# A change to a kernel

A Trainium2 kernel in Tile for eight cores. Each change is traced through the code before it is run; then its result is given, and at the end why.

## The inputs

From the reference program:

~~~python
D_MODEL = 1024
BATCH = 1
SEQ = 2048
DEPTH = 1
D_MIX = D_MODEL
D_LRU = D_MIX // 2
LRU_HEADS = 8
LRU_HEAD_DIM = D_LRU // LRU_HEADS
LRU_CONV = 4
LRU_C = 8.0
D_POOL = D_MIX - D_LRU
POOL_WINDOWS = (2, 4, 8, 16)
POOL_GROUPS = len(POOL_WINDOWS)
POOL_GROUP_DIM = D_POOL // POOL_GROUPS
D_IN = 2 * D_LRU + D_POOL
D_FF = 3 * D_MODEL
FFN_CONV = 3
D_PLE = 256
EPS = 1e-6
kernel_name = 'hybrid_rglru_pool_block'
_drawn_inputs = setup_float32
def setup_float32(seed: int = 0) -> dict:
    key = jax.random.key(0)
    ks = jax.random.split(key, 26)
    f32 = jnp.float32
    def nrm(k, shape, fan_in):
        return jax.random.normal(k, shape, f32) * (fan_in ** -0.5)
    def gain(k, shape):
        return 1.0 + 0.05 * jax.random.normal(k, shape, f32)
    def small(k, shape):
        return 0.02 * jax.random.normal(k, shape, f32)
    a_target = jax.random.uniform(ks[9], (DEPTH, D_LRU), f32, 0.9, 0.999)
    base = a_target ** (1.0 / LRU_C)
    lam = jnp.log(base) - jnp.log1p(-base)
    return {
        'x': jax.random.normal(ks[0], (BATCH, SEQ, D_MODEL), f32),
        'p': jax.random.normal(ks[1], (DEPTH, BATCH, SEQ, D_PLE), f32),
        'g_mix': gain(ks[2], (DEPTH, D_MODEL)),
        'w_in': nrm(ks[3], (DEPTH, D_MODEL, D_IN), D_MODEL),
        'w_conv_lru': nrm(ks[4], (DEPTH, LRU_CONV, D_LRU), LRU_CONV),
        'b_conv_lru': small(ks[5], (DEPTH, D_LRU)),
        'w_a': nrm(ks[6], (DEPTH, LRU_HEADS, LRU_HEAD_DIM, LRU_HEAD_DIM), LRU_HEAD_DIM),
        'b_a': small(ks[7], (DEPTH, D_LRU)),
        'w_x': nrm(ks[8], (DEPTH, LRU_HEADS, LRU_HEAD_DIM, LRU_HEAD_DIM), LRU_HEAD_DIM),
        'b_x': small(ks[10], (DEPTH, D_LRU)),
        'lam': lam,
        'w_pool': nrm(ks[11], (DEPTH, POOL_GROUPS, POOL_GROUP_DIM, POOL_GROUP_DIM), POOL_GROUP_DIM),
        'b_pool': small(ks[12], (DEPTH, D_POOL)),
        'pool_scale': gain(ks[13], (DEPTH, D_POOL)),
        'w_out': nrm(ks[14], (DEPTH, D_MIX, D_MODEL), D_MIX),
        'g_ffn': gain(ks[15], (DEPTH, D_MODEL)),
        'w_up': nrm(ks[16], (DEPTH, D_MODEL, 2 * D_FF), D_MODEL),
        'w_conv_ffn': nrm(ks[17], (DEPTH, FFN_CONV, 2 * D_FF), FFN_CONV),
        'b_conv_ffn': small(ks[18], (DEPTH, 2 * D_FF)),
        'w_down': nrm(ks[19], (DEPTH, D_FF, D_MODEL), D_FF),
        'g_ple': gain(ks[20], (DEPTH, D_MODEL)),
        'w_ple_gate': nrm(ks[21], (DEPTH, D_MODEL, D_MODEL), D_MODEL),
        'b_ple_gate': small(ks[22], (DEPTH, D_MODEL)),
        'w_ple_proj': nrm(ks[23], (DEPTH, D_PLE, D_MODEL), D_PLE),
        'g_final': gain(ks[24], (D_MODEL,)),
    }
def setup_float32(seed=0):
    import zlib
    import numpy as np
    out = dict(_drawn_inputs(seed))
    spreads = {}
    factors = {'b_a': 36.713,
     'b_x': 28.019,
     'b_pool': 4.837,
     'b_conv_ffn': 4.577,
     'g_ple': 8.0,
     'b_ple_gate': 47.963}
    for name, (base, spread) in spreads.items():
        noise = np.random.default_rng([zlib.crc32(name.encode()), seed]).standard_normal(out[name].shape)
        drawn = base * np.exp(spread * noise) if base else spread * noise
        out[name] = __import__('jax').numpy.asarray(drawn.astype(out[name].dtype))
    for name, factor in factors.items():
        out[name] = (out[name] * factor).astype(out[name].dtype)
    return out
def setup_inputs():
    return {k: jnp.asarray(v).astype(jnp.bfloat16) for k, v in setup_float32(0).items()}
~~~

## The kernel

This version passes the check below. Lines that stand in the diff are not repeated here, as marked.

~~~python
from contextlib import ExitStack
import numpy as np
from concourse import bass, mybir
from concourse.libnrt import (PhysicalAddress, get_dma_mask_from_physical,
                              logical_to_physical_core_id)
from concourse.masks import make_identity
AF = mybir.ActivationFunctionType
ALU = mybir.AluOpType
F32 = mybir.dt.float32
BF16 = mybir.dt.bfloat16
ET = mybir.EngineType
ALL = ("core_a", "core_b", "hbm")
P = 128
D = 1024
T = 256
HF = 2
J = T + HF
HX = 18
NX = T + HX
W = 512
KD = D // P
FF = 3072
NP = FF // P
EPS = 1e-6
GROUPS = [list(range(8))]
WINDOWS = (2, 4, 8, 16)
def input_shard_spec():
    return {"p": (None, None, ALL, None)}
def _core_tables():
    t = np.zeros((8, 64 + 64 + 80), np.float32)
    for c in range(8):
        t[c, 0] = 1.0 if c > 0 else 0.0
        m = np.array([1.0 if r < c else 0.0 for r in range(8)], np.float32)
        t[c, 8:40] = np.tile(m, 4)
        t[c, 40:72] = np.tile(1.0 - m, 4)
        for g, w in enumerate(WINDOWS):
            for j in range(HX):
                tok = c * T - HF + j
                t[c, 80 + g * HX + j] = w / min(max(tok, 0) + 1, w)
    return t
def kernel(tc, ins, outs):
    nc = tc.nc
    out = outs[0]
    x = ins["x"]
    act = nc.scalar.activation
    dve = nc.vector
    pool = nc.gpsimd
    mm = nc.tensor.matmul
    pid = nc.sync.partition_id()
    tab_np = _core_tables()
    NT = tab_np.shape[1]
    tab_d = nc.inline_tensor(tab_np, name="core_tab")
    with ExitStack() as es:
        cst = es.enter_context(tc.sbuf_pool(name="cst", bufs=1))
# ... lines 55 to 65 stand in the diff
            for h in range(parts):
                nc.sync.dma_start(
                    out=t[:, :, h * n:(h + 1) * n],
                    in_=src2d[:, c * W + h * n:c * W + (h + 1) * n].rearrange("(k p) f -> p k f", p=P))
            return t
        xo = cst.tile([P, 2, D], BF16, name="xo")
        xh = cst.tile([P, D], BF16, name="xh")
        tab = cst.tile([P, NT], F32, name="tab")
        wab = cst.tile([P, 2, 4, P], BF16, name="wab")
# ... lines 75 to 86 stand in the diff
        nc.sync.dma_start(out=xh[:HX], in_=x[0, bass.ds(hoff, HX), :])
        w_in = ins["w_in"][0]
        w_lru = wchunk(w_in, 0, "w_lru", 2)
        nc.sync.dma_start(
            out=tab[:], in_=tab_d[bass.ds(pid, 1), :].partition_broadcast(P))
        def rows_of(eng, names, t):
            r, at = 0, {}
            for k in names:
                ap = ins[k][0]
                ap = ap.rearrange("k c -> (k c)") if len(ap.shape) == 2 else ap
                m = ap.shape[0] // P
                eng.dma_start(out=t[r:r + m, :], in_=ap.rearrange("(r c) -> r c", c=P))
                at[k] = r
                r += m
            return at, r
        atA, nA = rows_of(nc.scalar, ("g_mix", "w_conv_lru", "b_conv_lru", "b_a", "b_x", "lam"), stA)
        for q, nm in enumerate(("w_a", "w_x")):
            wv = ins[nm][0].rearrange("(c two) i j -> two i c j", two=2)
            for h in range(2):
# ... lines 106 to 121 stand in the diff
        nc.sync.dma_start(out=wpool[:], in_=ins["w_pool"][0].rearrange("g c d -> c g d"))
        w_gt = wchunk(w_in, 1, "w_gt")
        w_out = [wchunk(ins["w_out"][0], c, f"w_out{c}") for c in (0, 1)]
        stf = cst.tile([96, 2, P], BF16, name="stf")
        wcf = ins["w_conv_ffn"][0].rearrange("k (r c) -> (k r) c", c=P)
        nc.sync.dma_start(out=stf[0:96, 0, :], in_=wcf[0:96])
        nc.sync.dma_start(out=stf[0:48, 1, :], in_=wcf[96:144])
        nc.sync.dma_start(out=stf[48:96, 1, :], in_=ins["b_conv_ffn"][0].rearrange("(r c) -> r c", c=P))
# ... lines 130 to 139 stand in the diff
        stat = cst.tile([P, 8], F32, name="stat")
        junk = mx.tile([P, D], BF16, name="junk")
        junk2 = mx.tile([P, D], BF16, name="junk2", tag="j2")
        act(junk[:], xo[:, 0, :], AF.Square, scale=1.0 / 32, accum_out=stat[:, 0:1])
        dve.scalar_tensor_tensor(junk2[:], xo[:, 1, :], 1.0 / D, xo[:, 1, :], ALU.mult, ALU.mult,
                                 accum_out=stat[:, 1:2])
        act(junk[:, :W], xh[:, :W], AF.Square, scale=1.0 / 32, accum_out=stat[:, 2:3])
        dve.scalar_tensor_tensor(junk2[:, W:], xh[:, W:], 1.0 / D, xh[:, W:], ALU.mult, ALU.mult,
                                 accum_out=stat[:, 3:4])
        dgr = mx.tile([P, 3, P], BF16, name="dgr")
        pool.tensor_scalar(stat[:, 4:6], stat[:, 0:2], EPS, 1.0, ALU.add, ALU.mult)
        pool.tensor_tensor(stat[:, 4:6], stat[:, 4:6], mhalf[:], ALU.pow)
        pool.tensor_scalar(stat[:, 6:7], stat[:, 2:3], stat[:, 3:4], EPS, ALU.add, ALU.add)
        pool.tensor_tensor(stat[:, 6:7], stat[:, 6:7], mhalf[:, 0:1], ALU.pow)
        colA = transpose_cols(stA[:], P, "colA")
        def ca_(nm, i=0, n=1):
            return colA[:, atA[nm] + i:atA[nm] + i + n]
        for a in range(2):
# ... lines 158 to 191 stand in the diff
        for c_ in (11, 9, 7, 5, 3):
            soft.append(lambda c_=c_: dve.scalar_tensor_tensor(q, q, 1.0 / c_, s2, ALU.add, ALU.mult))
# ... lines 194 to 214 stand in the diff
        vs = mx.tile([P, 4], F32, name="vs")
        av = mx.tile([P, 4, J], F32, name="av")
        a2 = mx.tile([P, 4, J], F32, name="a2")
        tt = mx.tile([P, 4, J], F32, name="tt", tag="tt")
        hh = mx.tile([P, 4, J], F32, name="hh")
        pp = mx.tile([P, 4, J], F32, name="pp")
# ... lines 221 to 257 stand in the diff
            sl = slice(2 * pr, 2 * pr + 2)
            pool.tensor_tensor(l1[:, sl, 1:], zp[:, sl, 1:], zp[:, sl, :NZ - 1], ALU.add)
# ... lines 260 to 289 stand in the diff
        dve.scalar_tensor_tensor(pr_(a2, 1), pr_(a2, 1), 1.0, pr_(tt, 1), ALU.add, ALU.mult)
        dve.tensor_tensor(vs[:], vs[:], vv[:, :, T], ALU.subtract)
        dve.tensor_tensor(vs[:], vs[:], vv[:, :, T + 1], ALU.subtract)
        for g, w in enumerate(WINDOWS):
            pool.tensor_scalar(wpa[:, 0, g, :], wpool[:, g, :], 1.0 / w, 1.0, ALU.mult, ALU.mult)
            pool.tensor_scalar(wpa[:, 1, g, :], wpool[:, g, :], -1.0, 1.0, ALU.mult, ALU.mult)
        pool_sums(0)
# ... lines 297 to 306 stand in the diff
            if pr == 0:
                p_scan(0)
            dve.tensor_tensor(gx(pr), pr_(a2, pr), gx(pr), ALU.mult)
# ... lines 310 to 329 stand in the diff
        def cb_(nm, i=0, n=1):
            return colB[:, atB[nm] + i:atB[nm] + i + n]
        bps = sm[:, 12, :]
# ... lines 333 to 340 stand in the diff
        l4 = mx.tile([P, NS], F32, name="l4")
        sbc = mx.tile([P, 4, HX], BF16, name="sbc")
        pool.tensor_tensor(l3[:, :, 7:], l2[:, 1:3, 7:NS], l2[:, 1:3, 3:NS - 4], ALU.add)
# ... lines 344 to 366 stand in the diff
            dve.tensor_tensor(pp[:, c, :], pp[:, c, :], gg[:, c, :], ALU.mult)
            pool.tensor_tensor(hh[:, c, :], hh[:, c, :], gg[:, c, :], ALU.mult)
        ca = mx.tile([P, 4, 8], F32, name="ca")
        ch = mx.tile([P, 4, 8], F32, name="ch")
        co = mx.tile([P, 4, 8], F32, name="co")
        ev = every[:].rearrange("p r (c t) -> p t c r", t=2)
        flat = lambda t: t.rearrange("p c r -> p (c r)")
        mk = tab[:, 8:40].rearrange("p (c r) -> p c r", r=8)
        dve.tensor_tensor(ca[:], ev[:, 0], mk, ALU.mult)
        dve.tensor_tensor(ch[:], ev[:, 1], mk, ALU.mult)
        dve.tensor_tensor(flat(ca[:]), flat(ca[:]), tab[:, 40:72], ALU.add)
        dve.memset(ca[:, :, 0:1], 0.0)
        dve.tensor_tensor_scan(flat(co[:]), flat(ca[:]), flat(ch[:]), 0.0, ALU.mult, ALU.add)
# ... lines 380 to 391 stand in the diff
        sq = mx.tile([P, KD, J], BF16, name="sq", tag="dgc")
        hps = []
        def wo(d, k):
            return w_out[d // 4][:, k, (d % 4) * P:(d % 4 + 1) * P]
        for d in range(KD):
            hp = bank("hp")
            hps.append(hp)
            sl = slice(d * P, (d + 1) * P)
            for k in range(4):
                mm(hp[:, :J], wo(d, 4 + k), yT[:, 4 + k, :], start=(k == 0), stop=False,
                   skip_group_check=True)
            mm(hp[:, 0:HF], xh[:, sl], ident[:, HX - HF:HX], start=False, stop=False,
               skip_group_check=True)
            for a in range(2):
                mm(hp[:, HF + a * P:HF + (a + 1) * P], xo[:, a, sl], ident[:], start=False, stop=False,
                   skip_group_check=True)
        for k in range(2):
            for d in range(KD):
                mm(hps[d][:, :J], wo(d, k), yT[:, k, :], start=False, stop=False, skip_group_check=True)
        for d in range(KD):
            hp = hps[d]
# ... lines 413 to 436 stand in the diff
        def fbias(i):
            return cf1[:, 48 + i:49 + i]
        mxs.close()
        fp = es.enter_context(tc.sbuf_pool(name="fp", bufs=1, reuse_waits="tile"))
        hF = fp.tile([P, NP, T], BF16, name="hF")
        w_up, w_down = ins["w_up"][0], ins["w_down"][0]
        bg_bc = cst.tile([P, D], BF16, name="bg_bc")
        gf_bc = cst.tile([P, D], BF16, name="gf_bc")
        acc = {}
        for a in range(2):
            acc[a] = [bank("acc"), bank("acc")]
            for d in range(KD):
# ... lines 449 to 454 stand in the diff
        wdn, wple, og = [], [], []
        pT = fp.tile([P, 2, T], BF16, name="pT")
        proj = cst.tile([P, 2, D], BF16, name="proj")
        def proj_part(j):
            if j == 0:
                ptb = bank("ptb", BF16)
                for k in range(2):
                    for a in range(2):
                        nc.tensor.transpose(ptb[:, k * T + a * P:k * T + (a + 1) * P],
                                            ptok[:, a, k * P:(k + 1) * P], ident[:])
                dve.tensor_copy(pT[:].rearrange("p k t -> p (k t)"), ptb[:, :2 * T])
                return
            a, n = (j - 1) // 2, (j - 1) % 2
            pj = bank("pj")
            for k in range(2):
                mm(pj[:], pT[:, k, a * P:(a + 1) * P], wproj[:, k, n * W:(n + 1) * W],
                   start=(k == 0), stop=(k == 1))
            act(proj[:, a, n * W:(n + 1) * W], pj[:], AF.Identity, scale=0.5)
        LAG = 2
        for i in range(NP):
            if i % 4 == 0:
# ... lines 476 to 481 stand in the diff
                if i == 0:
                    nc.sync.dma_start(out=ptok[:], in_=ins["p"][0, 0].rearrange("(a q) c -> q a c", q=P))
                    nc.sync.dma_start(out=wproj[:], in_=ins["w_ple_proj"][0].rearrange("(k q) f -> q k f", q=P))
            cs = slice((i % 4) * P, (i % 4 + 1) * P)
            tl = []
            for half, w in enumerate((wg, wv_)):
                u = bank("u")
                for k in range(KD):
                    mm(u[:, :J], w[:, k, cs], vT[:, k, :], start=(k == 0), stop=(k == KD - 1))
                ti = half * NP + i
                t = fp.tile([P, T], F32, name="t", tag=f"t{half}", bufs=3)
                act(t[:], u[:, 2:2 + T], AF.Identity, scale=tap(2, ti), bias=fbias(ti))
                for k in (1, 0):
                    dve.scalar_tensor_tensor(t[:], u[:, k:k + T], tap(k, ti), t[:], ALU.mult, ALU.add)
                tl.append(t)
            act(tl[0][:], tl[0][:], AF.Gelu_apprx_tanh)
            dve.tensor_tensor(hF[:, i, :], tl[0][:], tl[1][:], ALU.mult)
            if i >= LAG:
                for n in range(2):
                    down(0, i - LAG, n * W, W)
            if i >= 8 and i % 3 == 2 and (i - 8) // 3 < 5:
                proj_part((i - 8) // 3)
        for c in range(2):
            wple.append(wchunk(ins["w_ple_gate"][0], c, f"wple{c}"))
        nc.sync.dma_start(out=bg_bc[:], in_=ins["b_ple_gate"][0:1, :].partition_broadcast(P))
        nc.sync.dma_start(out=gf_bc[:], in_=ins["g_final"][None, :].partition_broadcast(P))
        for k in range(KD):
            for c in range(2):
                pool.tensor_scalar(wple[c][:, k, :], wple[c][:, k, :], cb_("g_ple", k), 1.0, ALU.mult, ALU.mult)
        for s_ in range(4):
            og.append(wp.tile([P, KD, W], BF16, name=f"og{s_}", tag="w"))
        st2 = fp.tile([P, 2, 16], F32, name="st2")
        ple = {}
        def norm_col(a, src, dst):
            lo, n = src
            t = st2[:, a, 14:15]
            dve.tensor_scalar(t, st2[:, a, lo:lo + 1], st2[:, a, lo + 1:lo + 2], EPS, ALU.add, ALU.add)
            for j in range(2, n):
                dve.tensor_tensor(t, t, st2[:, a, lo + j:lo + j + 1], ALU.add)
            pool.tensor_tensor(st2[:, a, dst:dst + 1], t, mhalf[:, 0:1], ALU.pow)
        def ple_part(a, j, lo, n):
            if a not in ple:
                hb = fp.tile([P, D], BF16, name="hb", tag="hb", bufs=2)
                jk = fp.tile([P, W], BF16, name="jk", tag="jk", bufs=2)
                qT = fp.tile([P, D], BF16, name="qT", tag="qT", bufs=2)
                ple[a] = hb, jk, qT, bank("qps", BF16)
            hb, jk, qT, qps = ple[a]
            src = acc[a][lo // W][:, lo % W:lo % W + n]
            dve.tensor_copy(hb[:, lo:lo + n], src)
            act(jk[:, :n], src, AF.Square, scale=1.0 / 32, accum_out=st2[:, a, j:j + 1])
        def ple_tr(a, lo, n):
            hb, jk, qT, qps = ple[a]
            for k in range(lo // P, (lo + n) // P):
                nc.tensor.transpose(qps[:, k * P:(k + 1) * P], hb[:, k * P:(k + 1) * P], ident[:])
            dve.tensor_copy(qT[:, lo:lo + n], qps[:, lo:lo + n])
        def ple_mm(a, ks):
            hb, jk, qT, qps = ple[a]
            if 0 in ks:
                ple[a, "gp"] = [bank("gp"), bank("gp")]
            gp = ple[a, "gp"]
            for n in range(2):
                for k in ks:
                    mm(gp[n][:], qT[:, k * P:(k + 1) * P], wple[n][:, k, :],
                       start=(k == 0), stop=(k == KD - 1))
        def ple_out(a, width, cc):
            hb, jk, qT, qps = ple[a]
            gp = ple[a, "gp"]
            nsub = D // width
            for j in range(nsub):
                lo = j * width
                ns = slice(lo, lo + width)
                lg = fp.tile([P, W], F32, name="lg", tag="lg", bufs=2)
                lt = fp.tile([P, W], BF16, name="lt", tag="lt", bufs=2)
                h2 = acc[a][lo // W][:, lo % W:lo % W + width]
                dve.scalar_tensor_tensor(lg[:, :width], gp[lo // W][:, lo % W:lo % W + width],
                                         st2[:, a, 4:5], bg_bc[:, ns], ALU.mult, ALU.add)
                act(lt[:, :width], lg[:, :width], AF.Tanh, scale=0.5)
                dve.scalar_tensor_tensor(lt[:, :width], lt[:, :width], 1.0, proj[:, a, ns], ALU.add, ALU.mult)
                mm(h2, ident[:], lt[:, :width], start=False, stop=True, skip_group_check=True)
                act(jk[:, :width], h2, AF.Square, scale=1.0 / 32, accum_out=st2[:, a, 5 + j:6 + j])
            norm_col(a, (5, nsub), 10)
            r = st2[:, a, 10:11]
            fo = [fp.tile([P, W], BF16, name="fo", tag="fo", bufs=4) for _ in range(2)]
            dve.scalar_tensor_tensor(fo[0][:], acc[a][0][:], r, gf_bc[:, :W], ALU.mult, ALU.mult)
            gather(a, 0, fo[0], cc)
            fs = fp.tile([P, W], BF16, name="fs", tag="fs", bufs=1)
            act(fs[:], acc[a][1][:], AF.Identity, scale=r)
            dve.tensor_tensor(fo[1][:], fs[:], gf_bc[:, W:], ALU.mult)
            gather(a, 1, fo[1], cc)
        def gather(a, n, fo, cc):
            s_ = 2 * a + n
            dst = og[s_]
            for arm in tc.SwitchCoreId([ET.Pool], n=128):
                r = arm.logical % 8
                phys = [logical_to_physical_core_id(arm.logical - r + q_, arm.node_id_4, trn_type="TRN2")
                        for q_ in range(8)]
                pa = PhysicalAddress.from_phys(phys[0], node_id=arm.node_id_4)
                cc.remote_dma(dst[:, r, :], fo[:], remote_sem=cc.sems[s_],
                              dma_engine_mask=get_dma_mask_from_physical(phys[r], phys[0]),
                              pid=pa.pnc, routing_id=pa.rid)
                if r == 0:
                    total = sum(get_dma_mask_from_physical(f, phys[0]).bit_count() for f in phys)
                    cc.wait_inc(cc.sems[s_], total, acquire=[dst[:]])
            view = out[0].rearrange("(r a p) f -> a p r f", r=8, a=2)[a][:, :, n * W:(n + 1) * W]
            with tc.If(pid == 0):
                nc.sync.dma_start(out=view, in_=dst[:])
        with tc.collective(replica_groups=GROUPS, shared_outs=[t[:] for t in og], sems=4) as cc:
            for i in range(NP - LAG, NP):
                for n in range(2):
                    down(0, i, n * W, W)
            for n in range(2):
                ple_part(0, n, n * W, W)
            norm_col(0, (0, 2), 4)
            for i in range(8):
                down(1, i, 0, W)
            ple_tr(0, 0, D)
            for i in range(8, NP):
                down(1, i, 0, W)
            ple_mm(0, range(KD))
            ple_part(1, 0, 0, W)
            for i in range(NP):
                down(1, i, W, 256)
            ple_out(0, W, cc)
            ple_tr(1, 0, W)
            ple_part(1, 1, W, 256)
            for i in range(12):
                down(1, i, W + 256, 256)
            ple_tr(1, W, 256)
            for i in range(12, NP):
                down(1, i, W + 256, 256)
            ple_part(1, 2, W + 256, 256)
            ple_mm(1, range(6))
            ple_tr(1, W + 256, 256)
            ple_mm(1, range(6, KD))
            norm_col(1, (0, 3), 4)
            ple_out(1, 256, cc)
~~~

## The check

Each version is built for the chip and then run in the instruction-level simulator with its race detector on. The run must end, and the outputs must be finite and agree with the reference within bounds. A version can fail by a data race, a semaphore race, a deadlock, NaN or inf, wrong values, a read of memory that it has not written, or a refusal by the build. The simulator fills memory that was never written with NaN and refuses most reads of bytes that still belong to an earlier tile. Tile gives a tile its slot at its first write; tiles of one tag take their slots in the order in which the code first writes them, while other ready work may be reordered; a deadlock over slots is found when the kernel is built.

## Change 1, to the kernel above

~~~diff
--- before.py
+++ after.py
@@ -55,11 +55,11 @@
         wp = es.enter_context(tc.sbuf_pool(name="wp", bufs=7))
         wd = es.enter_context(tc.sbuf_pool(name="wd", bufs=6))
         es.enter_context(tc.manual_schedule(engines={ET.PE}))
+        ps = es.enter_context(tc.psum_pool(name="ps", bufs=8))
         front = ExitStack()
-        psa = front.enter_context(tc.psum_pool(name="psa", bufs=4))
-        front.enter_context(tc.manual_schedule(engines={ET.Activation, ET.DVE, ET.Pool}))
-        def bank2(name, dt=F32):
-            return psa.tile([P, 2, W if dt == F32 else 2 * W], dt, name=name, tag="bk2")
+        front.enter_context(tc.manual_schedule(engines={ET.Activation, ET.DVE, ET.Pool, ET.SP}))
+        def bank(name, dt=F32):
+            return ps.tile([P, W if dt == F32 else 2 * W], dt, name=name, tag="bk")
         def wchunk(src2d, c, name, parts=1):
             t = wp.tile([P, KD, W], BF16, name=name, tag="w")
             n = W // parts
@@ -75,12 +75,19 @@
         stA = cst.tile([P, P], BF16, name="stA")
         stB = cst.tile([P, P], BF16, name="stB")
         warm = cst.tile([P, W], BF16, name="warm")
+        eps = cst.tile([P, 1], F32, name="eps")
+        dve.memset(eps[:], EPS)
+        dum = cst.tile([P, 1], F32, name="dum")
+        act(dum[:], eps[:], AF.Exp)
         dve.memset(warm[:], 0.0)
         dve.memset(stA[:], 0.0)
         dve.memset(xh[:], 0.0)
         dve.memset(wab[:], 0.0)
         ident = cst.tile([P, P], BF16, name="ident")
         make_identity(nc, ident[:])
+        every = cst.tile([P, 8, 8], F32, name="every")
+        exch = ExitStack()
+        xcc = exch.enter_context(tc.collective(replica_groups=GROUPS, shared_outs=[every[:]], sems=1))
         for a in range(2):
             nc.sync.dma_start(out=xo[:, a, :], in_=x[0, bass.ds(pid * T + a * P, P), :])
         hoff = (pid + 7) % 8 * T + (T - HX)
@@ -106,16 +113,11 @@
                 pool.dma_start(out=wab[h * 64:(h + 1) * 64, q, :, h * 64:(h + 1) * 64], in_=wv[h])
         mhalf = cst.tile([P, 2], F32, name="mhalf")
         dve.memset(mhalf[:], -0.5)
-        eps = cst.tile([P, 1], F32, name="eps")
-        dve.memset(eps[:], EPS)
-        dum = cst.tile([P, 1], F32, name="dum")
         mean1 = cst.tile([P, P], BF16, name="mean1")
         dve.memset(mean1[:], 1.0 / D)
-        hid = cst.tile([P, P], BF16, name="hid")
-        dve.tensor_scalar(hid[:], ident[:], 0.5, None, ALU.mult)
-        wps = bank2("wps")
+        wps = bank("wps")
         for i in range(17):
-            mm(wps[:, 0, :], warm[:, :P], warm[:], start=True, stop=True)
+            mm(wps[:], warm[:, :P], warm[:], start=True, stop=True)
         w_pl = wchunk(w_in, 2, "w_pl")
         atB, nB = rows_of(nc.sync, ("b_pool", "pool_scale", "g_ffn", "g_ple"), stB)
         wpool = cst.tile([P, 4, P], BF16, name="wpool")
@@ -130,10 +132,10 @@
         ptok = cst.tile([P, 2, 256], BF16, name="ptok")
         wproj = cst.tile([P, 2, D], BF16, name="wproj")
         def transpose_cols(src, n, name):
-            pst = bank2("pst", BF16)
-            nc.tensor.transpose(pst[:, 0, :n], src, ident[:n, :n])
+            pst = bank("pst", BF16)
+            nc.tensor.transpose(pst[:, :n], src, ident[:n, :n])
             t = cst.tile([P, n], F32, name=name)
-            dve.tensor_copy(t[:], pst[:, 0, :n])
+            dve.tensor_copy(t[:], pst[:, :n])
             return t
         mxs = ExitStack()
         mx = mxs.enter_context(tc.sbuf_pool(name="mx", bufs=1))
@@ -158,34 +160,25 @@
             dve.tensor_scalar(dgr[:, a, :], ident[:], stat[:, 4 + a:5 + a], None, ALU.mult)
         dve.tensor_scalar(dgr[:, 2, :HX], ident[:, :HX], stat[:, 6:7], tab[:, 0:1], ALU.mult, ALU.mult)
         uT = mx.tile([P, KD, NX], BF16, name="uT", tag="uT")
-        for kk in range(KD // 2):
-            pt_ = bank2("ptr")
-            for h in range(2):
-                k = 2 * kk + h
-                sl = slice(k * P, (k + 1) * P)
-                mm(pt_[:, h, HX:HX + P], xo[:, 0, sl], dgr[:, 0, :], start=True, stop=True,
-                   skip_group_check=True)
-                mm(pt_[:, h, HX + P:NX], xo[:, 1, sl], dgr[:, 1, :], start=False, stop=True,
-                   skip_group_check=True)
-                mm(pt_[:, h, 0:HX], xh[:, sl], dgr[:, 2, :HX], start=False, stop=True,
-                   skip_group_check=True)
-            act(uT[:, 2 * kk, :], pt_[:, 0, :NX], AF.Identity, scale=ca_("g_mix", 2 * kk))
-            dve.tensor_scalar(uT[:, 2 * kk + 1, :], pt_[:, 1, :NX], ca_("g_mix", 2 * kk + 1), None, ALU.mult)
-        dgc = mx.tile([P, 4, 4, P], BF16, name="dgc", tag="dgc")
-        diag = [(lambda c=c, k=k: dve.tensor_scalar(
-            dgc[:, k, c, :], ident[:], ca_("w_conv_lru", 4 * k + c), 0.5, ALU.mult, ALU.mult))
-            for c in range(4) for k in range(4)]
+        for k in range(KD):
+            pt_ = bank("ptr")
+            sl = slice(k * P, (k + 1) * P)
+            mm(pt_[:, HX:HX + P], xo[:, 0, sl], dgr[:, 0, :], start=True, stop=True, skip_group_check=True)
+            mm(pt_[:, HX + P:NX], xo[:, 1, sl], dgr[:, 1, :], start=False, stop=True, skip_group_check=True)
+            mm(pt_[:, 0:HX], xh[:, sl], dgr[:, 2, :HX], start=False, stop=True, skip_group_check=True)
+            if k % 2:
+                dve.tensor_scalar(uT[:, k, :], pt_[:, :NX], ca_("g_mix", k), None, ALU.mult)
+            else:
+                act(uT[:, k, :], pt_[:, :NX], AF.Identity, scale=ca_("g_mix", k))
+        half = cst.tile([P, 28], F32, name="half")
+        pool.tensor_scalar(half[:], colA[:, atA["w_conv_lru"]:atA["w_conv_lru"] + 28], 0.5, 1.0, ALU.mult, ALU.mult)
+        def hc(nm, i):
+            o = atA[nm] - atA["w_conv_lru"] + i
+            return half[:, o:o + 1]
         sm = cst.tile([P, 24, 4], F32, name="sm")
         lam = ca_("lam", 0, 4)
         neg, ab, e, d2, s, s2, q, sp, s4 = (sm[:, i, :] for i in range(9))
-        soft = [lambda: dve.tensor_scalar(neg, lam, -1.0, None, ALU.mult),
-                lambda: dve.tensor_tensor(ab, lam, neg, ALU.max),
-                lambda: (act(e, ab, AF.Exp, scale=-1.0),
-                         dve.tensor_scalar(sp, neg, 0.0, None, ALU.max)),
-                lambda: None,
-                lambda: None,
-                lambda: dve.tensor_scalar(d2, e, 2.0, None, ALU.add),
-                lambda: dve.reciprocal(d2, d2),
+        soft = [lambda: dve.reciprocal(d2, d2),
                 lambda: dve.tensor_tensor(s, e, d2, ALU.mult),
                 lambda: dve.tensor_tensor(s2, s, s, ALU.mult),
                 lambda: dve.tensor_scalar(q, s2, 1.0 / 13, None, ALU.mult)]
@@ -194,21 +187,22 @@
         soft += [lambda: dve.scalar_tensor_tensor(q, q, 1.0, s, ALU.add, ALU.mult),
                  lambda: dve.scalar_tensor_tensor(sp, q, 2.0, sp, ALU.mult, ALU.add),
                  lambda: dve.tensor_scalar(s4, sp, 4.0, None, ALU.mult)]
-        for i in range(max(len(diag), len(soft))):
-            if i < len(diag):
-                diag[i]()
-            if i < len(soft):
-                soft[i]()
-        def bias_rows(dst, row):
-            mm(dst, stA[:], hid[:, row:row + 1].to_broadcast([P, J]), start=False, stop=True)
-        def inproj(z, w, c, lo):
+        soft = iter(soft)
+        pool.tensor_scalar(neg, lam, -1.0, 1.0, ALU.mult, ALU.mult)
+        act(ab, lam, AF.Abs)
+        act(e, ab, AF.Exp, scale=-1.0)
+        pool.tensor_scalar(sp, neg, 0.0, 1.0, ALU.max, ALU.mult)
+        pool.tensor_scalar(d2, e, 2.0, 1.0, ALU.add, ALU.mult)
+        def inproj(w, c, lo, name):
+            z = bank(name)
             for k in range(KD):
-                mm(z[:, c % 2, :NX - lo], w[:, k, c * P:(c + 1) * P], uT[:, k, lo:],
+                mm(z[:, :NX - lo], w[:, k, c * P:(c + 1) * P], uT[:, k, lo:],
                    start=(k == 0), stop=(k == KD - 1))
+            return z
         LZ = HX - HF - 3
         NL = NX - LZ
         NZ = NX - 1
-        zl = mx.tile([P, 4, NL], BF16, name="zl")
+        xc = mx.tile([P, 4, J], F32, name="xc")
         xcb = mx.tile([P, 4, J], BF16, name="xcb")
         tg = mx.tile([P, 4, 2, J], F32, name="tg")
         vv = mx.tile([P, 4, J], F32, name="vv")
@@ -221,37 +215,34 @@
         zp = mx.tile([P, 4, NZ], BF16, name="zp")
         yT = mx.tile([P, KD, J], BF16, name="yT")
         mine = mx.tile([P, 4, 2], F32, name="mine")
-        every = mx.tile([P, 8, 8], F32, name="every")
         zero = mx.tile([P, J], F32, name="zero")
         wpa = cst.tile([P, 3, 4, P], BF16, name="wpa")
         pool.memset(zero[:], 0.0)
-        def lru_conv(pr):
-            xc = bank2("xc")
-            for h in range(2):
-                c = 2 * pr + h
-                for k in range(4):
-                    mm(xc[:, h, :J], dgc[:, k, c, :], zl[:, c, k:k + J], start=(k == 0), stop=False)
-                bias_rows(xc[:, h, :J], atA["b_conv_lru"] + c)
-            act(xcb[:, 2 * pr:2 * pr + 2, :], xc[:, :, :J], AF.Identity)
-        def gate_mm(c):
-            g = bank2("g")
+        def conv_act(c, z):
+            act(xc[:, c, :], z[:, 3:3 + J], AF.Identity, scale=hc("w_conv_lru", 12 + c),
+                bias=hc("b_conv_lru", c))
+        def conv(c, z):
+            for k in range(3):
+                dve.scalar_tensor_tensor(xcb[:, c, :] if k == 2 else xc[:, c, :], z[:, k:k + J],
+                                         hc("w_conv_lru", 4 * k + c), xc[:, c, :], ALU.mult, ALU.add)
+                for f in (next(soft, None),):
+                    if f:
+                        f()
+        def gate(c):
             for q_, nm in enumerate(("b_a", "b_x")):
-                mm(g[:, q_, :J], wab[:, q_, c, :], xcb[:, c, :], start=True, stop=False)
-                bias_rows(g[:, q_, :J], atA[nm] + c)
-            return g
-        def gate_act(c, g):
-            act(tg[:, c, :, :], g[:, :, :J], AF.Tanh)
+                g = bank("g")
+                mm(g[:, :J], wab[:, q_, c, :], xcb[:, c, :], start=True, stop=True)
+                act(tg[:, c, q_, :], g[:, :J], AF.Tanh, bias=hc(nm, c))
+        def vcol(c):
             dve.scalar_tensor_tensor(vv[:, c, :], tg[:, c, 0, :], 1.0, s4[:, c:c + 1].to_broadcast([P, J]),
                                      ALU.add, ALU.mult, accum_out=vs[:, c:c + 1])
         def pr_(t, pr):
             return t[:, 2 * pr:2 * pr + 2, :]
         def gx(pr):
             return tg[:, 2 * pr:2 * pr + 2, 1, :]
-        def pool_in(pr):
-            z = bank2("zp")
-            inproj(z, w_pl, 2 * pr, 1)
-            inproj(z, w_pl, 2 * pr + 1, 1)
-            return z
+        def pool_in(g):
+            z = inproj(w_pl, g, 1, "zp")
+            act(zp[:, g, :], z[:, :NZ], AF.Identity)
         l1 = mx.tile([P, 4, NZ], BF16, name="l1", tag="l1")
         l2 = mx.tile([P, 3, NZ], BF16, name="l2", tag="l2")
         def pool_sums(pr):
@@ -260,30 +251,27 @@
             lo = max(2 * pr, 1)
             pool.tensor_tensor(l2[:, lo - 1:2 * pr + 1, 3:], l1[:, lo:2 * pr + 2, 3:],
                                l1[:, lo:2 * pr + 2, 1:NZ - 2], ALU.add)
-        z0 = bank2("zl")
-        inproj(z0, w_lru, 0, LZ)
-        inproj(z0, w_lru, 1, LZ)
-        act(pr_(zl, 0), z0[:, :, :NL], AF.Identity)
-        z1 = bank2("zl")
-        inproj(z1, w_lru, 2, LZ)
-        lru_conv(0)
-        inproj(z1, w_lru, 3, LZ)
-        dve.tensor_copy(pr_(zl, 1), z1[:, :, :NL])
-        g0 = gate_mm(0)
-        g1 = gate_mm(1)
-        gate_act(0, g0)
-        gate_act(1, g1)
-        lru_conv(1)
+        zs = [inproj(w_lru, c, LZ, "zl") for c in range(4)]
+        for c in range(4):
+            conv_act(c, zs[c])
+        conv(0, zs[0])
+        conv(1, zs[1])
+        gate(0)
+        pool_in(0)
+        conv(2, zs[2])
+        vcol(0)
+        gate(1)
+        conv(3, zs[3])
+        vcol(1)
+        pool_in(1)
+        gate(2)
         act(pr_(tt, 0), pr_(vv, 0), AF.Tanh)
-        zq0 = pool_in(0)
         act(pr_(a2, 0), pr_(vv, 0), AF.Exp, scale=-2.0)
         dve.scalar_tensor_tensor(gx(0), gx(0), 1.0, pr_(xcb, 0), ALU.add, ALU.mult)
-        g2 = gate_mm(2)
-        g3 = gate_mm(3)
-        gate_act(2, g2)
-        gate_act(3, g3)
+        gate(3)
+        vcol(2)
+        vcol(3)
         dve.scalar_tensor_tensor(pr_(a2, 0), pr_(a2, 0), 1.0, pr_(tt, 0), ALU.add, ALU.mult)
-        dve.tensor_copy(pr_(zp, 0), zq0[:, :, :NZ])
         act(pr_(tt, 1), pr_(vv, 1), AF.Tanh)
         act(pr_(a2, 1), pr_(vv, 1), AF.Exp, scale=-2.0)
         dve.scalar_tensor_tensor(gx(1), gx(1), 1.0, pr_(xcb, 1), ALU.add, ALU.mult)
@@ -297,10 +285,10 @@
         act(pr_(av, 0), pr_(vv, 0), AF.Exp, scale=-1.0)
         act(pr_(av, 1), pr_(vv, 1), AF.Exp, scale=-1.0)
         act(mine[:, :, 0], vs[:], AF.Exp, scale=-1.0)
-        zq1 = pool_in(1)
         act(pr_(a2, 0), pr_(a2, 0), AF.Sqrt)
         act(pr_(a2, 1), pr_(a2, 1), AF.Sqrt)
-        dve.tensor_copy(pr_(zp, 1), zq1[:, :, :NZ])
+        pool_in(2)
+        pool_in(3)
         def p_scan(c):
             dve.tensor_tensor_scan(pp[:, c, :], av[:, c, :], zero[:], 1.0, ALU.mult, ALU.add)
         for pr in range(2):
@@ -310,20 +298,15 @@
             dve.tensor_scalar(gx(pr)[:, :, 0:HF], gx(pr)[:, :, 0:HF], tab[:, 0:1], None, ALU.mult)
             for c in (2 * pr, 2 * pr + 1):
                 dve.tensor_tensor_scan(hh[:, c, :], av[:, c, :], tg[:, c, 1, :], 0.0, ALU.mult, ALU.add)
+        dve.tensor_copy(mine[:, :, 1], hh[:, :, T - 1])
+        (recv,) = xcc.sems
+        xcc.remote_dma_broadcast_einops(
+            every[:], mine[:].rearrange("p a b -> p (a b)"), remote_sem=recv,
+            repeat="R p f -> S p R f")
+        xcc.wait_inc(recv, 16, acquire=[every[:]])
+        exch.close()
         pool_sums(1)
-        dve.tensor_copy(mine[:, :, 1], hh[:, :, T - 1])
-        with tc.collective(replica_groups=GROUPS, shared_outs=[every[:]], sems=1) as cc:
-            (recv,) = cc.sems
-            cc.remote_dma_broadcast_einops(
-                every[:], mine[:].rearrange("p a b -> p (a b)"), remote_sem=recv,
-                repeat="R p f -> S p R f")
-            cc.wait_inc(recv, 16, acquire=[every[:]])
-        zg = []
-        for pr in range(2):
-            z = bank2("zg")
-            inproj(z, w_gt, 2 * pr, HX - HF)
-            inproj(z, w_gt, 2 * pr + 1, HX - HF)
-            zg.append(z)
+        zg = [inproj(w_gt, c, HX - HF, "zg") for c in range(4)]
         colB = transpose_cols(stB[:nB], nB, "colB")
         cf0 = transpose_cols(stf[:, 0, :], 96, "cf0")
         cf1 = transpose_cols(stf[:, 1, :], 96, "cf1")
@@ -333,8 +316,8 @@
         dve.tensor_tensor(bps, cb_("b_pool", 0, 4), cb_("pool_scale", 0, 4), ALU.mult)
         p_scan(1)
         gg = mx.tile([P, 4, J], F32, name="gg", tag="tt")
-        for pr in range(2):
-            act(pr_(gg, pr), zg[pr][:, :, :J], AF.Gelu_apprx_tanh)
+        for c in range(4):
+            act(gg[:, c, :], zg[c][:, :J], AF.Gelu_apprx_tanh)
         NS = NZ - J + HX
         o = NZ - J
         l3 = mx.tile([P, 2, NS], F32, name="l3")
@@ -344,23 +327,16 @@
         pool.tensor_tensor(l4[:, 15:], l3[:, 1, 15:], l3[:, 1, 7:NS - 8], ALU.add)
         for g, src in enumerate((l1[:, 0], l2[:, 0], l3[:, 0], l4)):
             pool.tensor_tensor(sbc[:, g, :], src[:, o:NS], tab[:, 80 + g * HX:80 + (g + 1) * HX], ALU.mult)
-        for pr in range(2):
-            yp = bank2("yp")
-            for h in range(2):
-                g = 2 * pr + h
-                src = l1[:, 0] if g == 0 else l2[:, g - 1]
-                mm(yp[:, h, :J], wpa[:, 1, g, :], zp[:, g, o:], start=True, stop=False,
-                   skip_group_check=True)
-                for sft in range(0, WINDOWS[g], 4):
-                    mm(yp[:, h, HX:J], wpa[:, 0, g, :], src[:, o + HX - sft:NZ - sft], start=False,
-                       stop=False, skip_group_check=True)
-                mm(yp[:, h, 0:HX], wpa[:, 0, g, :], sbc[:, g, :], start=False, stop=True,
-                   skip_group_check=True)
-            for h in range(2):
-                g = 2 * pr + h
-                act(yT[:, 4 + g, :], yp[:, h, :J], AF.Identity, scale=cb_("pool_scale", g),
-                    bias=bps[:, g:g + 1])
-        act(dum[:], gg[:, 3, J - 1:J], AF.Sqrt, scale=0.0)
+        for g in range(4):
+            yp = bank("yp")
+            src = l1[:, 0] if g == 0 else l2[:, g - 1]
+            mm(yp[:, :J], wpa[:, 1, g, :], zp[:, g, o:], start=True, stop=False, skip_group_check=True)
+            for sft in range(0, WINDOWS[g], 4):
+                mm(yp[:, HX:J], wpa[:, 0, g, :], src[:, o + HX - sft:NZ - sft], start=False,
+                   stop=False, skip_group_check=True)
+            mm(yp[:, 0:HX], wpa[:, 0, g, :], sbc[:, g, :], start=False, stop=True, skip_group_check=True)
+            act(yT[:, 4 + g, :], yp[:, :J], AF.Identity, scale=cb_("pool_scale", g), bias=bps[:, g:g + 1])
+        act(dum[:], gg[:, 3, J - 1:J], AF.Ln, scale=0.0, bias=eps[:])
         for c in range(4):
             if c > 1:
                 p_scan(c)
@@ -380,12 +356,6 @@
         for c in range(4):
             dve.scalar_tensor_tensor(yT[:, c, :], pp[:, c, :], co[:, c, 7:8], hh[:, c, :],
                                      ALU.mult, ALU.add)
-        front.close()
-        ps = es.enter_context(tc.psum_pool(name="ps", bufs=8, reuse_waits="tile"))
-        def bank(name, dt=F32):
-            return ps.tile([P, W if dt == F32 else 2 * W], dt, name=name, tag="bk")
-        mid = ExitStack()
-        mid.enter_context(tc.manual_schedule(engines={ET.Activation, ET.DVE, ET.Pool}))
         hT = cst.tile([P, KD, J], BF16, name="hT")
         vT = cst.tile([P, KD, J], BF16, name="vT")
         hg = mx.tile([P, KD, J], BF16, name="hg", tag="uT")
@@ -413,24 +383,25 @@
             for k in range(2, 4):
                 mm(hp[:, :J], wo(d, k), yT[:, k, :], start=False, stop=(k == 3), skip_group_check=True)
             act(sq[:, d, :], hp[:, :J], AF.Square)
-            if d in (1, 3, 5):
+            if d % 2:
                 act(hT[:, d, :], hp[:, :J], AF.Identity)
             else:
                 dve.tensor_copy(hT[:, d, :], hp[:, :J])
-        for d in (0, 2, 1, 4, 3, 6, 5, 7):
-            dve.tensor_scalar(hg[:, d, :], hT[:, d, :], cb_("g_ffn", d), None, ALU.mult)
+            if d >= 1:
+                e_ = pool if d - 1 in (0, 2, 4) else dve
+                e_.tensor_scalar(hg[:, d - 1, :], hT[:, d - 1, :], cb_("g_ffn", d - 1), 1.0, ALU.mult, ALU.mult)
+        dve.tensor_scalar(hg[:, 7, :], hT[:, 7, :], cb_("g_ffn", 7), 1.0, ALU.mult, ALU.mult)
+        dve.tensor_scalar(hg[:, :, 0:HF], hg[:, :, 0:HF], tab[:, 0:1], None, ALU.mult)
         ss = bank("ss")
         for d in range(KD):
             mm(ss[:, :J], mean1[:], sq[:, d, :], start=(d == 0), stop=(d == KD - 1))
         rf = mx.tile([P, J], F32, name="rf")
         rs = mx.tile([P, J], BF16, name="rs")
-        act(rf[:], ss[:, :J], AF.Sqrt, bias=eps[:])
-        with nc.allow_low_precision(reason="scale of bf16 activations"):
-            dve.reciprocal(rs[:], rf[:])
-        dve.tensor_scalar(rs[:, 0:HF], rs[:, 0:HF], tab[:, 0:1], None, ALU.mult)
+        act(rf[:], ss[:, :J], AF.Ln, bias=eps[:])
+        act(rs[:], rf[:], AF.Exp, scale=-0.5)
         for d in range(KD):
             dve.tensor_tensor(vT[:, d, :], hg[:, d, :], rs[:], ALU.mult)
-        mid.close()
+        front.close()
         def tap(k, i):
             r = k * 48 + i
             return (cf0 if r < 96 else cf1)[:, r % 96:r % 96 + 1]
@@ -449,6 +420,8 @@
                 mm(acc[a][d // 4][:, (d % 4) * P:(d % 4 + 1) * P],
                    hT[:, d, HF + a * P:HF + (a + 1) * P], ident[:],
                    start=(d % 4 == 0), stop=False, skip_group_check=True)
+        def gate_loads(t):
+            dve.tensor_copy(t[:, 0, 0:8], every[:, 0, :])
         def down(a, i, lo, n):
             mm(acc[a][lo // W][:, lo % W:lo % W + n], hF[:, i, a * P:(a + 1) * P],
                wdn[i // 4][:, i % 4, lo:lo + n], start=False, stop=(i == NP - 1), skip_group_check=True)
@@ -476,6 +449,8 @@
                 wg = wchunk(w_up, i // 4, "wg")
                 wv_ = wchunk(w_up, 6 + i // 4, "wv")
                 t = wd.tile([P, 4, D], BF16, name="wdn", tag="wdn")
+                if i == 0:
+                    gate_loads(t)
                 nc.sync.dma_start(out=t[:], in_=w_down[i * P:(i + 4) * P, :].rearrange(
                     "(k p) f -> p k f", p=P))
                 wdn.append(t)
~~~

### Trace

1. The hunks in order.
 - Pools: `psa` (4 two-bank tiles) goes, `ps` (8 one-bank tiles, tag `bk`) comes, and SP joins the manual engines.
 - `eps`, `dum` and an early Exp move up. `every` moves to `cst`, and `xcc` is opened early.
 - `hid` goes; `wps` and `pst` use one bank.
 - The `ptr` loop takes one bank per k. `dgc` and its diagonals go; `half` and `hc` come.
 - `soft` loses its first entries and becomes an iterator.
 - `inproj` allocates its own bank. `zl` becomes `xc` F32; the conv moves from PE to DVE; gates take bias from `hc`.
 - The LRU schedule is reordered, with `vcol` split out.
 - Pool inputs are per group, and the exchange uses `xcc`.
 - `zg`, `gg` and `yp` work per column; the dummy becomes Ln.
 - `front.close()` moves to after the norm; rs becomes Ln then Exp; some `hg` products go to Pool.
 - `gate_loads` copies `every` into the first `wdn` tile.

2. Banks. Does 8-deep rotation suffice? The PE order is wps, pst, ptr x8, zl x4, g x2, zp, g x2, zp, g x2, g x2, zp, zp, zg x4, pst x3, yp x4, hp x8, ss. The four zl are held long (until `conv` on DVE), which leaves four rotating. Each g is read by the next `act`, and each zp by an `act`. The eight hp need every earlier bank released: zg by the Gelus, pst by the `dve.tensor_copy`, yp by the Identities, all earlier in code. `ss` needs hp 0, released by Square and the copy, both emitted before it. No cycle is seen. Each F32 output is at most NX = 274 columns in a 512-column bank.

3. `hc` offsets. `atA` runs g_mix 0 to 7, w_conv_lru 8 to 23, b_conv_lru 24 to 27, b_a 28 to 31, b_x 32 to 35. So `half[28]` covers 16 + 4 + 4 + 4. `hc("b_x", 3)` gives 27, the last column. `conv_act` uses tap 12+c and `conv` uses taps 4k+c for k = 0 to 2, four taps in all with 0.5 applied. These indices hold. The later `for half, w in enumerate(...)` rebinds `half` after the last `hc` call, so it does no harm.

4. New operands. `pool.tensor_scalar` on `half`, `neg`, `sp`, `d2` and `hg` touches SBUF only, which the Trainium skill's page on PSUM requires of GpSimd. The DVE conv reads one PSUM input `z` plus SBUF `xc`, and that page allows one PSUM tensor input per VectorE instruction. Both are legal.

5. The softplus chain. Who writes each `sm` row, and when? Pool writes `neg`, ACT writes `ab` and `e`, and Pool writes `sp` and `d2`, all straight after `soft = iter(soft)`. The remaining rows wait in the iterator. Its entries are: 1 `reciprocal(d2)`, 2 `s`, 3 `s2`, 4 `q`; then five from `for c_ in (11, 9, 7, 5, 3)`, numbers 5 to 9; then `soft +=` three: 10 `q` times s, 11 `sp`, 12 `s4 = 4*sp`. Total 12.

6. Draining. `conv` has `for k in range(3)`, and each trip runs `for f in (next(soft, None),)`, a tuple of one, so it pops one entry. One `conv` call pops 3 and four calls pop 12. The total matches, so every entry runs by the end of `conv(3)`. Is that early enough for the reader of `s4`?

7. The schedule by hand.
 - `conv(0, zs[0])` pops 1 to 3: d2, s, s2.
 - `conv(1, zs[1])` pops 4 to 6: q, c_ = 11, c_ = 9.
 - `gate(0)` and `pool_in(0)` pop nothing.
 - `conv(2, zs[2])` pops 7 to 9: c_ = 7, 5, 3.
 - `vcol(0)` is emitted here.
 - `gate(1)`, then `conv(3, zs[3])` pops 10 to 12, with 12 writing `s4`.
 - `vcol(1)` follows.
 So `vcol(0)` stands before the write of `s4`.

8. What `vcol(0)` reads: `s4[:, c:c + 1].to_broadcast([P, J])` with c = 0, that is `sm[:, 8, 0]`. Could another line have filled row 8? `sm` is a fresh `cst` tile. The printed lines write rows 0 to 7 by name, row 8 only in entry 12, and `bps` is row 12, written much later. No memset of `sm` is printed in the hunk that creates it. Row 8 has no earlier writer.

9. Could scheduling repair the order? DVE is in `front.enter_context(tc.manual_schedule(engines={ET.Activation, ET.DVE, ET.Pool, ET.SP}))`, so its code order stands. Dependencies are traced in code order too: a read before the write is a write-after-read edge, which pins entry 12 after `vcol(0)`. In the old code every `soft` entry was emitted by the `for i in range(max(len(diag), len(soft)))` loop before any gate; that loop is removed. The read of unwritten bytes is therefore certain on every core and every run. The bytes hold the simulator's NaN fill, and `vv[:, 0, :]` and `vs[:, 0:1]` would take it.

10. Exchange. `xcc` opens before the loads. The remote write and `xcc.wait_inc(recv, 16, acquire=[every[:]])` stand after `mine` is complete: column 0 by the Exp of `vs`, column 1 by the copy of `hh`. `every` now lives in `cst`, so `mxs.close()` does not release it before `gate_loads` reads it. No peer needs an instruction that comes after its own wait, so no loop of waits appears.

11. `gate_loads` writes eight columns of the first `wdn` tile, and the DMA then overwrites the whole tile as a tracked write-after-write. It only delays the load.

12. The norm. `act(rf[:], ss[:, :J], AF.Ln, bias=eps[:])` then `Exp` with scale -0.5 gives (ms + eps)^-0.5. The halo mask moves from `rs` to `hg[:, :, 0:HF]`, emitted after all eight `hg` products and before `vT`. On core 0 the masked value is a finite number times zero, so this holds.

13. Weighing. Banks, offsets, the exchange and the norm close. The fault met first is `vcol(0)` reading `sm[:, 8, 0]` three softplus steps before `s4` is written, on every schedule. It should appear as a read of memory never written. The forecast is a failure by that read.

Verdict before the run: it reads memory that it has not written, or goes out of bounds (chance of passing: 3 in 100).

### Result

The version read memory that it had not written, or went out of bounds.

~~~text
concourse.bass_interp.WorkerFailure: Worker process crashed during simulation: 1 (exit code 1), 2 (exit code 1), 3 (exit code 1), 4 (exit code 1), 5 (exit code 1), 6 (exit code 1), 7 (exit code 1), 8 (exit code 1)
Worker 1 raised RuntimeError: Attempt to read data for sbuf tensor sm_260 (id: 35) accessed memory that's uninitialized
(The other workers' errors are in this exception's `raised`, and on stderr.)
~~~

## Trying a fix

Steps 7 to 9 found it: `sm_260` in worker 1's message is `sm`, whose row 8 is `s4`, and `vcol(0)` reads it before `conv(3, zs[3])` pops its write. The read has to follow that call, which keeps the iterator's spacing; `vcol(1)` to `vcol(3)` already do.

~~~diff
--- before.py
+++ after.py
@@ -260,7 +260,7 @@
         pool_in(0)
         conv(2, zs[2])
-        vcol(0)
         gate(1)
         conv(3, zs[3])
+        vcol(0)
         vcol(1)
         pool_in(1)
~~~

All twelve entries are popped before the first `vcol`, so row 8 is written when it is read. The conv needs nothing from `vcol(0)`, and the Tanh and Exp over `pr_(vv, 0)` still come later. Bank order and space stay as built. What remains is a fault that the early stop hid, in the exchange opened early or in the new norm; both look sound, so a pass is likely. Chance of passing: 85 in 100.

The patched version passed the check.

The patched version passed the simulator check; it was not run on a chip. The patch cures the fault: entry 12 now stands before `vcol(0)` in DVE code order, so the same bytes are read after their write. It gives up the place of `vcol(0)` between the last two conv calls. The later `vcol` calls need no mending. The early exchange and the new norm passed only as part of the whole.

## Why change 1 failed

The deciding rule is in the code: DVE is under `tc.manual_schedule`, and dependencies follow code order, so the early read is never moved behind the later write. In the kernel before the change the `for i in range(max(len(diag), len(soft)))` loop emitted every entry before any gate.

A chip would be harmed too, by the code: `vv[:, 0, :]` and `vs[:, 0:1]` would be computed from whatever bytes row 8 held. Not run on a chip.

The trace in hindsight. The forecast was right, by the true cause. Steps 5 to 9 decided it, and they hold on a recount.

Step 2 is false at "Each F32 output is at most NX = 274 columns in a 512-column bank": `mm(wps[:], warm[:, :P], warm[:], start=True, stop=True)` writes 512 F32 columns, which fill the bank exactly. The output still fits, so the verdict does not change. Step 1 is inexact at "an early Exp move up": the diff adds `act(dum[:], eps[:], AF.Exp)` and removes no such line. That does not touch the verdict either.

The result settles the doubt of step 8 whether another line fills row 8: the memory was uninitialized. Banks, the exchange and the norm in steps 2, 10 and 12 are borne out by the patched version as a whole, in the simulator alone.

To carry over. When a chain of small instructions is moved into an iterator drained a fixed number per call, count, in code order, the entries popped before each line outside the chain that reads one of its results.
